# A change to a kernel

A Trainium2 kernel in raw Bass. Each change is traced through the code before it is run; then its result is given, and at the end why.

## The inputs

From the reference program:

~~~python
D_MODEL = 1024
BATCH = 1
SEQ = 1024
DEPTH = 1
DEC_BATCH = 1
DEC_SEQ = 32
PAST_LEN = 1024
CHUNK = 64
HEAD_DIM = 64
H_A = 8
H_B = 8
KV_B = 2
G_B = H_B // KV_B
H_IDX = 8
D_IDX = 64
TOPK_MAX = 256
LEFT_CHUNKS = 8
A_WIN = LEFT_CHUNKS * CHUNK
REL_CLIP = 128
N_BUCKETS = 32
T5_MAX_DIST = 128
D_FF = -(-8 * D_MODEL // (3 * 256)) * 256
Q_BLOCK = 128
EPS = 1e-6
NEG = -1e30
WA = H_A * HEAD_DIM
WB = H_B * HEAD_DIM
WKVB = KV_B * HEAD_DIM
SPLITS = [WA, WA, WA, WB, WKVB, WKVB, H_IDX * D_IDX, D_IDX, H_IDX]
D_IN = sum(SPLITS)
IDX_SCALE = (H_IDX ** -0.5) * (D_IDX ** -0.5)
kernel_name = 'hybrid_chunkband_dsa_stream_step'
_drawn_inputs = setup_inputs
def setup_inputs(seed: int = 0) -> dict:
    key = jax.random.key(seed)
    ks = jax.random.split(key, 24)
    def nrm(k, shape, s):
        return jax.random.normal(k, shape, jnp.float32) * s
    a_cache = min(A_WIN, PAST_LEN)
    return {
        'x_prompt': nrm(ks[0], (BATCH, SEQ, D_MODEL), 1.0),
        'x_sample': nrm(ks[1], (DEC_BATCH, DEC_SEQ, D_MODEL), 1.0),
        'cache_a_k': nrm(ks[2], (DEPTH, DEC_BATCH, a_cache, H_A, HEAD_DIM), 1.0),
        'cache_a_v': nrm(ks[3], (DEPTH, DEC_BATCH, a_cache, H_A, HEAD_DIM), 1.0),
        'cache_b_k': nrm(ks[4], (DEPTH, DEC_BATCH, PAST_LEN, KV_B, HEAD_DIM), 1.0),
        'cache_b_v': nrm(ks[5], (DEPTH, DEC_BATCH, PAST_LEN, KV_B, HEAD_DIM), 1.0),
        'cache_b_kidx': nrm(ks[6], (DEPTH, DEC_BATCH, PAST_LEN, D_IDX), 1.0),
        'c_prompt': nrm(ks[7], (BATCH, D_MODEL), 1.0),
        'c_sample': nrm(ks[8], (DEC_BATCH, D_MODEL), 1.0),
        'w_ada': nrm(ks[9], (DEPTH, D_MODEL, 6 * D_MODEL), 0.3 * D_MODEL ** -0.5),
        'b_ada': nrm(ks[10], (DEPTH, 6 * D_MODEL), 0.01),
        'g_mix_pre': 1.0 + nrm(ks[11], (DEPTH, D_MODEL), 0.01),
        'g_mix_post': 1.0 + nrm(ks[12], (DEPTH, D_MODEL), 0.01),
        'w_in': nrm(ks[13], (DEPTH, D_MODEL, D_IN), D_MODEL ** -0.5),
        'w_out': nrm(ks[14], (DEPTH, WA + WB, D_MODEL), (WA + WB) ** -0.5),
        'rel_bias_a': nrm(ks[15], (DEPTH, H_A, 2 * REL_CLIP + 1), 0.5),
        't5_bias': nrm(ks[16], (N_BUCKETS, H_B), 0.5),
        'g_ffn_pre': 1.0 + nrm(ks[17], (DEPTH, D_MODEL), 0.01),
        'g_ffn_post': 1.0 + nrm(ks[18], (DEPTH, D_MODEL), 0.01),
        'w_gate': nrm(ks[19], (DEPTH, D_MODEL, D_FF), D_MODEL ** -0.5),
        'w_up': nrm(ks[20], (DEPTH, D_MODEL, D_FF), D_MODEL ** -0.5),
        'w_down': nrm(ks[21], (DEPTH, D_FF, D_MODEL), D_FF ** -0.5),
    }
def setup_inputs(seed=0):
    import zlib
    import numpy as np
    out = dict(_drawn_inputs(seed))
    spreads = {}
    factors = {'g_mix_pre': 3.063, 'g_mix_post': 8.0, 'g_ffn_pre': 8.0, 'g_ffn_post': 8.0}
    for name, (base, spread) in spreads.items():
        noise = np.random.default_rng([zlib.crc32(name.encode()), seed]).standard_normal(out[name].shape)
        drawn = base * np.exp(spread * noise) if base else spread * noise
        out[name] = __import__('jax').numpy.asarray(drawn.astype(out[name].dtype))
    for name, factor in factors.items():
        out[name] = (out[name] * factor).astype(out[name].dtype)
    return out
~~~

## The kernel

This version passes the check below. Parts that the changes do not touch are left out, as marked.

~~~python
import math
from contextlib import ExitStack
import numpy as np
import concourse.bass as bass
from concourse import mybir
F32 = mybir.dt.float32
I32 = mybir.dt.int32
ALU = mybir.AluOpType
ACT = mybir.ActivationFunctionType
AX = mybir.AxisListType
P = 128
D = 1024
KT = D // P
SEQ, DEC, PAST = 1024, 32, 1024
NT = SEQ // P + 1
SAMPLE = NT - 1
NTOK = SEQ + DEC
CHUNK, HD, HEADS = 64, 64, 8
# ... lines 19 to 22 left out
DFF = 2816
FT = DFF // P
DIN = 2888
EPS = 1e-6
BIG = 1e30
IDX_SCALE = (8 ** -0.5) * (64 ** -0.5)
NAT_W = 840
STRIP_A, STRIP_B = 768, 384
# ... lines 31 to 37 stand in the diff
R_LO, R_HI, R_MID, R_CNT, R_P, R_NP = 376, 384, 392, 400, 408, 416
R_NM, R_SUM, R_RINV = 424, 440, 456
R_SSM, R_RM, R_SSY, R_RY, R_SSF, R_RF = 472, 484, 496, 508, 520, 532
R_HALF, R_NSURE, R_NEED, R_TMP = 544, 545, 546, 548
R_M01 = 560
QA, QB, QI = 1024, 5248, 9472
KA, KB, KI = 13696, 17920, 20032
# ... lines 45 to 47 left out
HT = 36840
X = 45288
def rows_of(t):
    return DEC if t == SAMPLE else P
def first_key(t):
    return max(0, P * t - WIN)
def width_a(t):
    return WIN + DEC if t == SAMPLE else P * (t + 1) - first_key(t)
def width_b(t):
    return PAST + DEC if t == SAMPLE else P * (t + 1)
def score_at(t):
    return X + sum(width_b(s) for s in range(2, t))
def pieces(lo, hi, step):
    out = []
    while lo < hi:
        e = min(hi, (lo // step + 1) * step)
        out.append((lo, e))
        lo = e
    return out
def ring_plan(width, lag_ot, lag_w):
    units = [(t, h) for t in range(NT) for h in range(HEADS)]
    last = len(units) + 24
    plan = []
    for s in range(last):
# ... lines 72 to 75 left out
            items += [("T", u, b, min(4, blocks - b)) for b in range(0, blocks, 4)]
        for t in range(NT):
            if s == 8 * t + 8 + lag_ot:
                items.append(("O", t))
            if lag_w and s in (8 * t + 8 + lag_w, 8 * t + 9 + lag_w):
                items.append(("W", t, s - (8 * t + 8 + lag_w)))
        plan.append(items)
# ... lines 83 to 89 stand in the diff
        d_strip_b = nc.dram_tensor("scratch_strip_b", [HEADS, P, STRIP_B], F32, kind="Internal").ap()
        d_y = nc.dram_tensor("scratch_y", [NTOK, D], F32, kind="Internal").ap()
# ... lines 92 to 106 stand in the diff
        transposed(**S)
# ... lines 108 to 117 stand in the diff
    x_in = [sem(f"x_in{i}") for i in range(5)]
    ada_in = [sem(f"ada_in{i}") for i in range(3)]
    wnat_in = ctx.wnat_in = sem("wnat_in")
    silu_done, ada_mm, ada_row = sem("silu_done"), sem("ada_mm"), sem("ada_row")
    ss_zero, ss_done, var_done, rstd_done, xn_done = (sem(n) for n in (
        "ss_zero", "ss_done", "var_done", "rstd_done", "xn_done"))
    ident_done, strip_mm, strip_done, strip_out = (sem(n) for n in (
        "ident_done", "strip_mm", "strip_done", "strip_out"))
    ada_out, mod_in, mod_done = sem("ada_out"), sem("mod_in"), sem("mod_done")
    x_at = [KA + D * t for t in range(NT)]
    tab_a, strip_a, tab_b, hot_b, strip_b = (CA + 7168, HT + 6144, CA + 7456, CA + 7472, HT + 6912)
    junk = X + 6144
    def x_sem(t):
        return x_in[4 if t == SAMPLE else t // 2]
    with nc.Block() as block:
        @block.sync
        def _(sp):
            sp.dma_start(T3(R_C, 2, KT)[:, 0, :], ins["c_prompt"][0].rearrange("(p t) -> p t", t=KT)).then_inc(c_in, 16)
            sp.dma_start(T3(R_C, 2, KT)[:, 1, :], ins["c_sample"][0].rearrange("(p t) -> p t", t=KT)).then_inc(c_in, 16)
            xp = ins["x_prompt"][0].rearrange("(t p) d -> p t d", p=P)
            for c in range(12):
                if c >= 3:
                    sp.wait_ge(ada_mm, c - 2)
                sp.dma_start(T3(QA + 4096 * (c % 3), KT, 512), w_ada[:, :, 512 * c:512 * c + 512]).then_inc(ada_in[c % 3], 16)
                if c == 1:
                    sp.dma_start(T(HT, 6 * D, 2), ins["b_ada"][0].partition_broadcast(2)).then_inc(b_in, 16)
                if 2 <= c < 6:
                    i = c - 2
                    sp.dma_start(T3(x_at[2 * i], 2, D), xp[:, 2 * i:2 * i + 2, :]).then_inc(x_in[i], 16)
                if c == 6:
                    sp.dma_start(T(x_at[SAMPLE], D, DEC), ins["x_sample"][0]).then_inc(x_in[4], 16)
            w_in = ins["w_in"][0].rearrange("(t p) n -> p t n", p=P)
# ... lines 150 to 180 left out
        def _(act):
# ... lines 182 to 184 left out
            for t in range(NT):
# ... lines 186 to 189 left out
                nc.scalar.activation(T(junk, D, r), T(x_at[t], D, r), ACT.Square,
                                     accum_out=T(R_SS + t, 1, r)).then_inc(ss_done, 1)
        @block.tensor
        def _(pe):
# ... lines 194 to 197 left out
            for c in range(12):
# ... lines 199 to 202 left out
                for k in range(KT):
                    mm = nc.tensor.matmul(B(c % 2, 512, 2), T3(R_SC, KT, 2)[:, k, :], w[:, k, :],
# ... lines 205 to 207 left out
        def _(dve):
            nc.vector.memset(T(R_SS, NT), 1.0).then_inc(ss_zero, 1)
            dve.wait_ge(tab_in, 48)
            tab = T(tab_a, 2 * REL + 1, HEADS)
            nc.vector.tensor_scalar(T(strip_a, 511, HEADS), view(tab, [[0, 511]], 2 * REL), -1.0, None, ALU.mult).then_inc(strip_done, 1)
            nc.vector.tensor_scalar(T(strip_a + 511, 257, HEADS), view(tab, [[-1, 257]], 2 * REL), -1.0, None, ALU.mult).then_inc(strip_done, 1)
            dve.wait_ge(strip_mm, 1)
            nc.vector.tensor_scalar(T(strip_b, STRIP_B, HEADS), B(7, STRIP_B, HEADS), -1.0, None, ALU.mult).then_inc(strip_done, 1)
            dve.wait_ge(b_in, 16)
            def ada_rows(c):
                dve.wait_ge(ada_mm, c + 1)
                nc.vector.tensor_tensor(T(X + 512 * c, 512, 2), B(c % 2, 512, 2), T(HT + 512 * c, 512, 2), ALU.add).then_inc(ada_row, 1)
            for c in range(8):
                ada_rows(c)
            dve.wait_ge(ss_done, NT)
            nc.vector.tensor_scalar(T(R_RSTD, NT), T(R_SS, NT), 1.0 / D, EPS, ALU.mult, ALU.add).then_inc(var_done, 1)
            dve.wait_ge(rstd_done, 1)
            for t in range(NT):
                r = rows_of(t)
                nc.vector.tensor_scalar(T(x_at[t], D, r), T(x_at[t], D, r), T(R_RSTD + t, 1, r), None, ALU.mult).then_inc(xn_done, 1)
# ... lines 228 to 230 left out
            for i in range(2):
                for c in range(2):
                    nc.vector.scalar_tensor_tensor(T(R_SCALE + 16 * i + 8 * c, KT), T(R_MOD + 32 * i + 16 + 8 * c, KT), 1.0,
                                                   T(R_G + 8 * i, KT), ALU.add, ALU.mult).then_inc(mod_done, 1)
def turn_pe(nc, pe, turned, ht_act, ht_dve, x_at, T, B, ident):
    for j in range(17):
        if j >= 4:
            pe.wait_ge(ht_dve if j % 2 else ht_act, (j - 4) // 2 + 1)
# ... lines 239 to 248 stand in the diff
        scale = T(R_SCALE + 16 * mod + 8 * cond + ct, 1)
        shift = T(R_MOD + 32 * mod + 8 * cond + ct, 1)
        if odd:
            return nc.vector.tensor_scalar(out, src, scale, shift, ALU.mult, ALU.add)
        return nc.scalar.activation(out, src, ACT.Identity, bias=shift, scale=scale)
    for j in range(odd, 17, 2):
# ... lines 255 to 264 stand in the diff
    nat_mm, nat_act, nat_dve, wi_done = sem("nat_mm"), sem("nat_act"), sem("nat_dve"), sem("wi_done")
    doubled = sem("doubled")
    k_turned, k_act, k_dve, stored = sem("k_turned"), sem("k_act"), sem("k_dve"), sem("stored_nat")
    wb_in = ctx.wb_in = [sem(f"wb_in{i}") for i in range(4)]
# ... lines 269 to 274 stand in the diff
        def _(sp):
            for m in range(4):
# ... lines 277 to 283 stand in the diff
            wn = T3(CA, KT, NAT_W)
            for t in range(NT):
                r = rows_of(t)
                b0 = 0 if t % 2 else 6
                if t >= 2:
                    pe.wait_ge(nat_dve, t - 1)
                    pe.wait_ge(nat_act, t - 1)
                for bank, lo, n in ((b0, 0, 512), (b0 + 1, 512, NAT_W - 512)):
                    for k in range(KT):
                        mm = nc.tensor.matmul(B(bank, n, r), T(HT + NTOK * k + P * t, r), wn[:, k, lo:lo + n],
                                              start=(k == 0), stop=(k == KT - 1))
                mm.then_inc(nat_mm, 1)
            pe.wait_ge(doubled, 2 * NT)
            for j, (which, dst, t0, n) in enumerate(k_units):
                if j >= 4:
                    pe.wait_ge(k_dve if j % 2 else k_act, (j - 4) // 2 + 1)
                for i in range(n):
                    r = rows_of(t0 + i)
                    mm = nc.tensor.transpose(B(2 + j % 4, r, c0=P * i), T(twice + 384 * (t0 + i) + P * which, P, r), ident[0:r, 0:r])
                mm.then_inc(k_turned, 1)
        def k_read(eng, odd, done):
            for j in range(odd, len(k_units), 2):
                col, dst, t0, n = k_units[j]
                w = DEC if t0 == SAMPLE else P * n
                eng.wait_ge(k_turned, j + 1)
                copy = nc.vector.tensor_copy if odd else nc.scalar.copy
# ... lines 310 to 316 stand in the diff
                nc.scalar.copy(T(NAT + NAT_W * t + 512, NAT_W - 512, r), B(1 if t % 2 else 7, NAT_W - 512, r)).then_inc(nat_act, 1)
# ... lines 318 to 324 stand in the diff
                nc.vector.tensor_copy(T(NAT + NAT_W * t, 512, r), B(0 if t % 2 else 6, 512, r)).then_inc(nat_dve, 1)
                dve.wait_ge(nat_act, t + 1)
                to = T(twice + 384 * t, 1, r)
                nc.vector.tensor_copy(view(to, [[P, 2], [HD, 2], [1, HD]]),
                                      view(T(NAT + NAT_W * t + N_KB, 1, r), [[HD, 2], [0, 2], [1, HD]])).then_inc(doubled, 1)
                nc.vector.tensor_copy(view(to, [[HD, 2], [1, HD]], 256),
                                      view(T(NAT + NAT_W * t + N_KI, 1, r), [[0, 2], [1, HD]])).then_inc(doubled, 1)
            dve.wait_ge(nat_act, NT)
            nc.vector.tensor_scalar(T3(R_WI, NT, HEADS)[:, 0:SAMPLE, :], view(T(NAT + N_WI, 1), [[NAT_W, SAMPLE], [1, HEADS]]),
                                    IDX_SCALE, None, ALU.mult).then_inc(wi_done, 1)
            nc.vector.tensor_scalar(T(R_WI + HEADS * SAMPLE, HEADS, DEC), T(NAT + NAT_W * SAMPLE + N_WI, HEADS, DEC),
                                    IDX_SCALE, None, ALU.mult).then_inc(wi_done, 1)
            k_read(dve, 1, k_dve)
        @block.gpsimd
        def _(pool):
            pool.wait_ge(nat_dve, NT)
            pool.wait_ge(nat_act, NT)
            nat = T3(NAT, NT, NAT_W)
            small = nat[0:DEC, SAMPLE, :]
            def flat(ap, heads=True):
                return ap[0, 0].rearrange("s h d -> s (h d)") if heads else ap[0, 0]
            for dst, src in (
                (flat(outs["b_k_p"]).rearrange("(t p) c -> p t c", p=P), nat[:, 0:SAMPLE, N_KB:N_KB + 128]),
                (flat(outs["b_v_p"]).rearrange("(t p) c -> p t c", p=P), nat[:, 0:SAMPLE, N_VB:N_VB + 128]),
                (flat(outs["b_i_p"], False).rearrange("(t p) c -> p t c", p=P), nat[:, 0:SAMPLE, N_KI:N_KI + HD]),
                (flat(outs["a_v_p"]).rearrange("(t p) c -> p t c", p=P), nat[:, 4:SAMPLE, 0:512]),
                (flat(outs["b_k_s"]), small[:, N_KB:N_KB + 128]),
                (flat(outs["b_v_s"]), small[:, N_VB:N_VB + 128]),
# ... lines 353 to 360 left out
M_DST = [KA, QA, QB, QI]
WB = X
def load_wb(nc, sp, ins, m, T3):
    w_in = ins["w_in"][0].rearrange("(t p) n -> p t n", p=P)
    col = M_SRC[m // 4] + P * (m % 4)
    return sp.dma_start(T3(WB + D * (m % 4), KT, P), w_in[:, :, col:col + P])
def transposed(ctx, nc, ins, outs, sem, T, T3, B, view, ident, **_):
# ... lines 368 to 375 left out
    with nc.Block() as block:
# ... lines 377 to 392 left out
        def _(pe):
            for m in range(16):
# ... lines 395 to 399 left out
                for i, (lo, n) in enumerate(((0, 512), (512, 512), (SEQ, DEC))):
                    for k in range(KT):
                        mm = nc.tensor.matmul(B(3 * (m % 2) + i, n), w[:, k, :], T(HT + NTOK * k + lo, n),
                                              start=(k == 0), stop=(k == KT - 1))
                mm.then_inc(proj_mm, 1)
                if m < len(aux):
                    kind, a, half = aux[m]
                    if m >= 2:
                        pe.wait_ge(aux_read, m - 1)
                    bank = 6 + m % 2
                    if kind == "ka":
                        pe.wait_ge(ka_in, 16)
                        for i in range(4):
                            mm = nc.tensor.transpose(B(bank, P, c0=P * i), T(kat + 512 * i + P * a, P), ident)
                    elif kind in ("kb", "ki"):
                        pe.wait_ge(*((kb_in, 64) if kind == "kb" else (ki_in, 32)))
                        for i in range(4):
                            at = kbt + 256 * (4 * half + i) + P * a if kind == "kb" else kit + P * (4 * half + i)
                            mm = nc.tensor.transpose(B(bank, P, c0=P * i), T(at, P), ident)
                    else:
# ... lines 420 to 422 left out
                        for c in range(4):
                            mm = nc.tensor.transpose(B(bank, P, r, c0=P * c), T(KA + NTOK * c + P * a, r), ident)
                    mm.then_inc(aux_turned, 1)
        @block.scalar
        def _(act):
            for m in range(16):
                scale = -HD ** -0.5 if 4 <= m < 12 else 1.0
                dst = M_DST[m // 4] + NTOK * (m % 4)
# ... lines 431 to 434 left out
        def _(dve):
            for m in range(16):
                scale = -HD ** -0.5 if 4 <= m < 12 else 1.0
                dst = M_DST[m // 4] + NTOK * (m % 4)
                dve.wait_ge(proj_mm, m + 1)
                nc.vector.tensor_scalar(T(dst + 512, 512), B(3 * (m % 2) + 1, 512), scale, None, ALU.mult).then_inc(proj_dve, 1)
                if m < len(aux):
                    kind, a, half = aux[m]
                    dve.wait_ge(aux_turned, m + 1)
                    bank = 6 + m % 2
# ... lines 445 to 457 left out
    ctx.v_in = sem("v_in")
    return ctx.v_in
BIAS_A, BIAS_B = HT, HT + 5120
def indexer(ctx, nc, ins, outs, sem, T, T3, B, view, ident, d_strip_a, d_strip_b, **_):
# ... lines 462 to 465 left out
    def bank(u):
        return 3 * (u % 2)
    with nc.Block() as block:
# ... lines 469 to 483 left out
        def _(pe):
            for u, (t, h) in enumerate(units):
                r, p0 = rows_of(t), HD * (h % 2)
# ... lines 487 to 489 left out
                for lo, hi in pieces(0, width_b(t), 512):
                    k = T((KI if t < SAMPLE else KIC if lo < PAST else KI + SEQ - PAST) + lo, hi - lo, HD, p0)
                    mm = nc.tensor.matmul(B(bank(u), hi - lo, r, c0=lo), q, k, start=True, stop=True)
# ... lines 493 to 522 left out
W_OUT = [KA + D * i for i in range(4)] + [CA + D * i for i in range(4)]
XB, G1, G1S, MB, JUNK = [HT, HT + 1024], HT + 2048, HT + 3072, HT + 4096, HT + 7168
ONAT = X + 7392
SCR = [X + 5280, X + 5280 + 1056]
def attention(band, ctx, nc, ins, outs, sem, T, T3, B, view, ident, d_ada, d_y, **_):
# ... lines 528 to 553 left out
        p0 = HD * (h % 2)
# ... lines 555 to 578 left out
    g1_done, ssm_done, varm, rm_done, m_scaled, y_done, ssy_done = (sem(f"{x}_{n}") for x in (
        "g1_done", "ssm", "varm", "rm", "m_scaled", "y_done", "ssy"))
    y_out = [sem(f"y_out{i}_{n}") for i in range(2)]
    bis = sem(f"bis_{n}")
    with nc.Block() as block:
# ... lines 584 to 600 left out
        def _(pe):
# ... lines 602 to 616 left out
            for s in range(steps):
# ... lines 618 to 633 left out
                for j, it in enumerate(plan[s]):
# ... lines 635 to 638 left out
                    if it[0] == "T":
# ... lines 640 to 643 left out
                        for i in range(nb):
                            k = block_rows(t, b0 + i)
                            mm = nc.tensor.transpose(B(bank, r, k, c0=P * i), T(pbuf[u % 3] + P * (b0 + i), k, r), ident[0:r, 0:r])
# ... lines 647 to 650 left out
                    elif it[0] == "O":
# ... lines 652 to 654 left out
                        for c in range(4):
                            mm = nc.tensor.transpose(B(bank, r, c0=P * c), T(ONAT + P * c, P, r), ident[0:r, 0:r])
                        mm.then_inc(ring_mm, 1)
                    else:
                        _, t, half = it
# ... lines 660 to 662 left out
                        for c in range(8):
                            o = T((QA if c < 4 else QB) + NTOK * (c % 4) + P * t, r)
                            mm = nc.tensor.matmul(B(bank, 512, r), o, T(W_OUT[c] + 512 * half, 512), start=(c == 0), stop=(c == 7))
# ... lines 666 to 668 left out
        def read_item(eng, name, q):
            it = items[q]
            bank = 4 + q % 2
            eng.wait_ge(ring_mm, q + 1)
            copy = nc.scalar.copy if name == "a" else nc.vector.tensor_copy
            done = ring_act if name == "a" else ring_dve
            if it[0] == "T":
# ... lines 676 to 683 left out
                dst, src = T(pts[i % 4], 512), B(bank, 512)
# ... lines 685 to 694 left out
            else:
                _, t, half = it
# ... lines 697 to 730 left out
        def _(dve):
# ... lines 732 to 736 left out
            def bisect(i, part):
                lo, hi, mid, cnt, p, np_ = (T(a, 7) for a in (R_LO, R_HI, R_MID, R_CNT, R_P, R_NP))
# ... lines 739 to 771 left out
            for s in range(steps):
# ... lines 773 to 789 left out
                for t in range(NT):
                    r = rows_of(t)
                    if s == 8 * t + 8 + 3:
# ... lines 793 to 798 left out
                        nc.vector.tensor_tensor(T3(ONAT, 8, HD, r), B(6 + t % 2, 512, r).rearrange("p (h d) -> p h d", h=8),
                                                view(T(R_RINV + 8 * (t % 2), 1, r), [[1, 8], [0, HD]]), ALU.mult).then_inc(o_read, 1)
                    if not band and s == 8 * t + 8 + 11:
                        dve.wait_ge(ssm_done, t + 1)
                        nc.vector.tensor_scalar(T(R_RM + t, 1, r), T(R_SSM + t, 1, r), 1.0 / D, EPS, ALU.mult, ALU.add).then_inc(varm, 1)
                        dve.wait_ge(rm_done, t + 1)
                        nc.vector.scalar_tensor_tensor(T(MB, D, r), T(MB, D, r), T(R_RM + t, 1, r), T(G1 if t < SAMPLE else G1S, D, r),
                                                       ALU.mult, ALU.mult).then_inc(m_scaled, 1)
# ... lines 807 to 812 left out
                elif s % 8 == 4 and s // 8 + 4 <= SAMPLE:
                    select(s // 8 + 4)
        @block.gpsimd
        def _(pool):
            if band:
                return
            for t in range(NT):
                r = rows_of(t)
# ... lines 821 to 823 left out
                pool.wait_ge(xb_in[t % 2], 16 * (t // 2 + 1))
                nc.gpsimd.tensor_tensor(T(XB[t % 2], D, r), T(XB[t % 2], D, r), T(MB, D, r), ALU.add).then_inc(y_done, 1)
                pool.wait_ge(y_done, t + 1)
                pool.wait_ge(ssy_done, t + 1)
                pool.dma_start(d_y[P * t:P * t + r, :], T(XB[t % 2], D, r)).then_inc(y_out[t % 2], 16)
            pool.wait_ge(y_out[0], 16 * (NT // 2 + 1))
# ... lines 830 to 854 stand in the diff
            nc.gpsimd.tensor_tensor(T(R_RY, SAMPLE), T(R_RY, SAMPLE), view(T(R_HALF, 1), [[0, SAMPLE]]), ALU.pow).then_inc(ry_done, 1)
            nc.gpsimd.tensor_tensor(T(R_RY + SAMPLE, 1, DEC), T(R_RY + SAMPLE, 1, DEC), T(R_HALF, 1, DEC), ALU.pow).then_inc(ry_done, 1)
# ... lines 857 to 866 stand in the diff
            nc.vector.tensor_scalar(T(R_RY + SAMPLE, 1, DEC), T(R_SSY + SAMPLE, 1, DEC), 1.0 / D, EPS, ALU.mult, ALU.add).then_inc(vary, 1)
            dve.wait_ge(ry_done, 2)
# ... lines 869 to 1005 stand in the diff
            for t in range(NT):
                r = rows_of(t)
# ... lines 1008 to 1014 stand in the diff
            for t in range(NT):
                r = rows_of(t)
# ... lines 1017 to 1028 stand in the diff
                dve.wait_ge(ssf_done, t + 1)
                nc.vector.tensor_scalar(T(R_RF + t, 1, r), T(R_SSF + t, 1, r), 1.0 / D, EPS, ALU.mult, ALU.add).then_inc(varf, 1)
# ... lines 1031 to 1037 stand in the diff
            for t in range(NT):
                r = rows_of(t)
                pool.wait_ge(varf, t + 1)
# ... lines 1041 to 1047 stand in the diff
    for m in range(STRIP_B):
        rel = m - 255
        n = abs(rel)
        big = exact + int(np.float32(math.log(max(n, 1) / exact)) / np.float32(math.log(128 / exact)) * (half - exact)) if n >= exact else 0
        hot[(half if rel > 0 else 0) + (n if n < exact else min(big, half - 1)), m] += 1.0
        hot[half - 1, m] -= 1.0
    return hot
INPUTS = ["x_prompt", "x_sample", "cache_a_k", "cache_a_v", "cache_b_k", "cache_b_v", "cache_b_kidx",
          "c_prompt", "c_sample", "w_ada", "b_ada", "g_mix_pre", "g_mix_post", "w_in", "w_out", "rel_bias_a",
          "t5_bias", "g_ffn_pre", "g_ffn_post", "w_gate", "w_up", "w_down"]
OUTPUTS = [("y_p", (1, SEQ, D)), ("y_s", (1, DEC, D)),
           ("a_k_p", (1, 1, WIN, 8, HD)), ("a_v_p", (1, 1, WIN, 8, HD)),
           ("b_k_p", (1, 1, SEQ, 2, HD)), ("b_v_p", (1, 1, SEQ, 2, HD)), ("b_i_p", (1, 1, SEQ, HD)),
           ("a_k_s", (1, 1, WIN, 8, HD)), ("a_v_s", (1, 1, WIN, 8, HD)),
           ("b_k_s", (1, 1, DEC, 2, HD)), ("b_v_s", (1, 1, DEC, 2, HD)), ("b_i_s", (1, 1, DEC, HD))]
def kernel(**inputs):
# ... lines 1064 to 1068 left out
    ins = {k: nc.dram_tensor(f"in_{k}", a.shape, mybir.dt.from_np(a.dtype), kind="ExternalInput").ap() for k, a in arrays.items()}
    outs = {k: nc.dram_tensor(f"out_{k}", shape, F32, kind="ExternalOutput").ap() for k, shape in OUTPUTS}
    build(nc, ins, outs)
    r = run_bass_kernel_spmd(nc, [{f"in_{k}": a for k, a in arrays.items()}], core_ids=[0])
    return tuple(r.results[0][f"out_{k}"] for k, _ in OUTPUTS)
~~~

## The check

Each version is built for the chip and then run in the instruction-level simulator with its race detector on. The run must end, and the outputs must be finite and agree with the reference within bounds. A version can fail by a data race, a semaphore race, a deadlock, NaN or inf, wrong values, a read of memory that it has not written, or a refusal by the build. The simulator fills memory that was never written with NaN and refuses most reads of bytes that still belong to an earlier tile.

## Change 1, to the kernel above

~~~diff
--- before.py
+++ after.py
@@ -31,7 +31,8 @@
 BISECTIONS = 24
 C_QA, C_KA, C_VA, C_QB, C_KB, C_VB, C_QI, C_KI = 0, 512, 1024, 1536, 2048, 2176, 2304, 2816
 N_VA, N_KB, N_VB, N_KI, N_WI = 0, 512, 640, 768, 832
-ARENA = 53200
+FR = mybir.dt.float32r
+SMALL, ARENA = 1024, 53200
 IDENT = 0
 R_C, R_SC, R_SS, R_RSTD = 128, 144, 160, 176
 R_MOD, R_G, R_SCALE, R_WI = 192, 256, 272, 304
@@ -83,7 +84,9 @@
     return units, plan
 def build(nc, ins, outs):
     with ExitStack() as ctx:
-        arena = ctx.enter_context(nc.sbuf_tensor("arena", [P, ARENA], F32))
+        small = ctx.enter_context(nc.sbuf_tensor("small", [P, SMALL], F32))
+        mixer = ExitStack()
+        arena = mixer.enter_context(nc.sbuf_tensor("arena", [P, ARENA - SMALL], F32))
         ps = ctx.enter_context(nc.psum_tensor("ps", [P, 4096], F32))
         d_ada = nc.dram_tensor("scratch_ada", [2, 6 * D], F32, kind="Internal").ap()
         d_strip_a = nc.dram_tensor("scratch_strip_a", [HEADS, P, STRIP_A], F32, kind="Internal").ap()
@@ -92,15 +95,17 @@
         def sem(name):
             return ctx.enter_context(nc.semaphore(name))
         def T(off, n, rows=P, p0=0):
-            return arena[p0:p0 + rows, off:off + n]
+            if off < SMALL:
+                return small[p0:p0 + rows, off:off + n]
+            return arena[p0:p0 + rows, off - SMALL:off - SMALL + n]
         def T3(off, a, b, rows=P, p0=0):
-            return arena[p0:p0 + rows, off:off + a * b].rearrange("p (a b) -> p a b", a=a)
+            return T(off, a * b, rows, p0).rearrange("p (a b) -> p a b", a=a)
         def B(bank, n, rows=P, p0=0, c0=0):
             return ps[p0:p0 + rows, bank * 512 + c0:bank * 512 + c0 + n]
         def view(ap, dims, shift=0):
             return bass.AP(ap.tensor, ap.offset + shift, [ap.ap[0]] + dims)
         ident = T(IDENT, P)
-        S = dict(ctx=ctx, nc=nc, ins=ins, outs=outs, arena=arena, ps=ps, sem=sem, T=T, T3=T3, B=B,
+        S = dict(ctx=ctx, nc=nc, ins=ins, outs=outs, ps=ps, sem=sem, T=T, T3=T3, B=B,
                  view=view, ident=ident, d_ada=d_ada, d_strip_a=d_strip_a, d_strip_b=d_strip_b, d_y=d_y)
         conditioning(**S)
         natural(**S)
@@ -108,10 +113,13 @@
         indexer(**S)
         attention(band=True, **S)
         attention(band=False, **S)
-        ffn_input(**S)
-        gate_up(**S)
-        down(**S)
-        result(**S)
+        mixer.close()
+        with nc.sbuf_tensor("hidden", [P, FT * NTOK], F32) as hidden:
+            with (nc.sbuf_tensor("h_hi", [P, KT * NTOK], FR) as h_hi, nc.sbuf_tensor("h_lo", [P, KT * NTOK], FR) as h_lo):
+                ffn_input(hidden=hidden, h_hi=h_hi, h_lo=h_lo, **S)
+                gate_up(hidden=hidden, h_hi=h_hi, h_lo=h_lo, **S)
+            down(hidden=hidden, **S)
+            result(hidden=hidden, **S)
 def conditioning(ctx, nc, ins, outs, sem, T, T3, B, view, ident, d_ada, d_strip_a, d_strip_b, **_):
     w_ada = ins["w_ada"][0].rearrange("(p t) n -> p t n", t=KT)
     c_in, b_in, tab_in = sem("c_in"), sem("b_in"), sem("tab_in")
@@ -239,10 +247,10 @@
         if j < 16:
             ct, half = j // 2, j % 2
             for i in range(4):
-                mm = nc.tensor.transpose(B(2 + j % 4, P, c0=P * i), T(x_at[4 * half + i] + P * ct, P), ident)
+                mm = nc.tensor.transpose(B(2 + j % 4, P, c0=P * i), x_at(4 * half + i, P * ct), ident)
         else:
             for ct in range(KT):
-                mm = nc.tensor.transpose(B(2 + j % 4, DEC, c0=DEC * ct), T(x_at[SAMPLE] + P * ct, P, DEC), ident[0:DEC, 0:DEC])
+                mm = nc.tensor.transpose(B(2 + j % 4, DEC, c0=DEC * ct), x_at(SAMPLE, P * ct), ident[0:DEC, 0:DEC])
         mm.then_inc(turned, 1)
 def turn_read(nc, eng, odd, turned, done, dest, mod, T, B):
     def one(out, src, cond, ct):
@@ -255,10 +263,10 @@
         eng.wait_ge(turned, j + 1)
         if j < 16:
             ct, half = j // 2, j % 2
-            one(T(dest + NTOK * ct + 512 * half, 512), B(2 + j % 4, 512), 0, ct).then_inc(done, 1)
+            one(dest(ct, 512 * half, 512), B(2 + j % 4, 512), 0, ct).then_inc(done, 1)
         else:
             for ct in range(KT):
-                one(T(dest + NTOK * ct + SEQ, DEC), B(2 + j % 4, DEC, c0=DEC * ct), 1, ct).then_inc(done, 1)
+                one(dest(ct, SEQ, DEC), B(2 + j % 4, DEC, c0=DEC * ct), 1, ct).then_inc(done, 1)
 HT_ACT, HT_DVE = 8 + KT, 8
 def natural(ctx, nc, ins, outs, sem, T, T3, B, view, ident, **_):
     turned, ht_act, ht_dve = sem("turned"), sem("ht_act"), sem("ht_dve")
@@ -269,6 +277,8 @@
     x_at = [KA + D * t for t in range(NT)]
     k_units = [(i, d, t0, n) for i, d in ((0, KB), (1, KB + NTOK), (2, KI))
                for t0, n in ((0, 4), (4, 4), (SAMPLE, 1))]
+    def ht_at(ct, lo, n):
+        return T(HT + NTOK * ct + lo, n)
     twice = X + 4096
     with nc.Block() as block:
         @block.sync
@@ -277,7 +287,7 @@
                 load_wb(nc, sp, ins, m, T3).then_inc(wb_in[m % 4], 16)
         @block.tensor
         def _(pe):
-            turn_pe(nc, pe, turned, ht_act, ht_dve, x_at, T, B, ident)
+            turn_pe(nc, pe, turned, ht_act, ht_dve, lambda t, c: T(KA + D * t + c, P, rows_of(t)), T, B, ident)
             pe.wait_ge(ht_act, HT_ACT)
             pe.wait_ge(ht_dve, HT_DVE)
             pe.wait_ge(ctx.wnat_in, 48)
@@ -310,7 +320,7 @@
                 copy(T(dst + P * t0, w), B(2 + j % 4, w)).then_inc(done, 1)
         @block.scalar
         def _(act):
-            turn_read(nc, act, 0, turned, ht_act, HT, 0, T, B)
+            turn_read(nc, act, 0, turned, ht_act, ht_at, 0, T, B)
             for t in range(NT):
                 r = rows_of(t)
                 act.wait_ge(nat_mm, t + 1)
@@ -318,7 +328,7 @@
             k_read(act, 0, k_act)
         @block.vector
         def _(dve):
-            turn_read(nc, dve, 1, turned, ht_dve, HT, 0, T, B)
+            turn_read(nc, dve, 1, turned, ht_dve, ht_at, 0, T, B)
             for t in range(NT):
                 r = rows_of(t)
                 dve.wait_ge(nat_mm, t + 1)
@@ -830,25 +840,26 @@
             pool.wait_ge(y_out[1], 16 * (NT // 2))
 def ps_cols(B, col, n, r):
     return B(0, n, r, c0=col)
-H2 = QA
-WG = H2 + KT * NTOK
-GU = WG + 4 * 2048
-YT = GU + FT * NTOK
-SG = 50112
-WD = YT
-WG_BUFS = 2
-def ffn_input(ctx, nc, ins, outs, sem, T, T3, B, view, ident, d_y, **_):
+NCH = 3
+CH = NTOK // NCH
+TERMS = ((0, 0), (0, 1), (1, 0))
+def ffn_input(ctx, nc, ins, outs, sem, T, T3, B, view, ident, d_y, hidden, h_hi, h_lo, **_):
     y_in = [sem(f"y_in{i}") for i in range(3)]
     vary, ry_done, yn_done = sem("vary"), sem("ry_done"), sem("yn_done")
-    turned, h2_act, h2_dve = sem("turned2"), sem("h2_act"), sem("h2_dve")
-    y_at = [YT + D * t for t in range(NT)]
+    turned, h2_act, h2_dve, cut_hi, cut_lo = (sem(x) for x in ("turned2", "h2_act", "h2_dve", "cut_hi_h", "cut_lo_h"))
+    h2 = D * NT
+    def y_at(t, c=0, n=D):
+        return hidden[0:rows_of(t), D * t + c:D * t + c + n]
+    def h_at(ct, lo, n):
+        return hidden[:, h2 + NTOK * ct + lo:h2 + NTOK * ct + lo + n]
     with nc.Block() as block:
         @block.sync
         def _(sp):
             yp = d_y[0:SEQ, :].rearrange("(t p) d -> p t d", p=P)
+            yt = hidden[:, 0:SEQ // P * D].rearrange("p (t d) -> p t d", d=D)
             for i in range(2):
-                sp.dma_start(T3(y_at[4 * i], 4, D), yp[:, 4 * i:4 * i + 4, :]).then_inc(y_in[i], 16)
-            sp.dma_start(T(y_at[SAMPLE], D, DEC), d_y[SEQ:NTOK, :]).then_inc(y_in[2], 16)
+                sp.dma_start(yt[:, 4 * i:4 * i + 4, :], yp[:, 4 * i:4 * i + 4, :]).then_inc(y_in[i], 16)
+            sp.dma_start(y_at(SAMPLE), d_y[SEQ:NTOK, :]).then_inc(y_in[2], 16)
         @block.gpsimd
         def _(pool):
             pool.wait_ge(vary, 2)
@@ -857,10 +868,14 @@
         @block.tensor
         def _(pe):
             pe.wait_ge(yn_done, NT)
-            turn_pe(nc, pe, turned, h2_act, h2_dve, y_at, T, B, ident)
+            turn_pe(nc, pe, turned, h2_act, h2_dve, lambda t, c: y_at(t, c, P), T, B, ident)
         @block.scalar
         def _(act):
-            turn_read(nc, act, 0, turned, h2_act, H2, 1, T, B)
+            turn_read(nc, act, 0, turned, h2_act, h_at, 1, T, B)
+            act.wait_ge(h2_act, HT_ACT)
+            act.wait_ge(h2_dve, HT_DVE)
+            for ct in range(KT):
+                nc.scalar.copy(h_hi[:, NTOK * ct:NTOK * (ct + 1)], h_at(ct, 0, NTOK)).then_inc(cut_hi, 1)
         @block.vector
         def _(dve):
             nc.vector.tensor_scalar(T(R_RY, SAMPLE), T(R_SSY, SAMPLE), 1.0 / D, EPS, ALU.mult, ALU.add).then_inc(vary, 1)
@@ -869,137 +884,169 @@
             for t in range(NT):
                 r = rows_of(t)
                 dve.wait_ge(y_in[2 if t == SAMPLE else t // 4], 16)
-                nc.vector.tensor_scalar(T(y_at[t], D, r), T(y_at[t], D, r), T(R_RY + t, 1, r), None, ALU.mult).then_inc(yn_done, 1)
-            turn_read(nc, dve, 1, turned, h2_dve, H2, 1, T, B)
-CHUNKS = ((0, 512), (512, 512), (SEQ, DEC))
-def gate_up(ctx, nc, ins, outs, sem, T, T3, B, view, ident, arena, **_):
-    wg_in = [sem(f"wg_in{i}") for i in range(2)]
-    gate_mm, up_mm, silu_done, gu_done = sem("gate_mm"), sem("up_mm"), sem("silu_ffn"), sem("gu_done")
-    w_gate = ins["w_gate"][0].rearrange("(t p) n -> p t n", p=P)
-    w_up = ins["w_up"][0].rearrange("(t p) n -> p t n", p=P)
-    sg = [SG, SG + NTOK]
-    with nc.Block() as block:
+                nc.vector.tensor_scalar(y_at(t), y_at(t), T(R_RY + t, 1, r), None, ALU.mult).then_inc(yn_done, 1)
+            turn_read(nc, dve, 1, turned, h2_dve, h_at, 1, T, B)
+            for ct in range(KT):
+                dve.wait_ge(cut_hi, ct + 1)
+                cols = slice(NTOK * ct, NTOK * (ct + 1))
+                nc.vector.tensor_tensor(h_lo[:, cols], h_at(ct, 0, NTOK), h_hi[:, cols].bitcast(F32), ALU.subtract).then_inc(cut_lo, 1)
+def gate_up(ctx, nc, ins, outs, sem, T, T3, B, view, ident, hidden, h_hi, h_lo, **_):
+    w_in = [sem("w_gate_in"), sem("w_up_in")]
+    cut_hi, cut_lo = [sem("gate_hi"), sem("up_hi")], [sem("gate_lo"), sem("up_lo")]
+    mm_done = [sem("gate_mm"), sem("up_mm")]
+    silu_done, gu_done = sem("silu_ffn"), sem("gu_done")
+    w_dram = [ins[x][0].rearrange("(t p) n -> p t n", p=P) for x in ("w_gate", "w_up")]
+    with ExitStack() as own:
+        raw = [own.enter_context(nc.sbuf_tensor(f"gu_raw{i}", [P, D], F32)) for i in range(2)]
+        cut = [[own.enter_context(nc.sbuf_tensor(f"gu_{x}{i}", [P, D], FR)) for x in ("hi", "lo")] for i in range(2)]
+        sg = own.enter_context(nc.sbuf_tensor("silu_gate", [P, NTOK], F32))
+        block = own.enter_context(nc.Block())
         @block.sync
         def _(sp):
-            def load(f, e):
-                for i, w in enumerate((w_gate, w_up)):
-                    sp.dma_start(T3(WG + 2048 * e + 1024 * i, KT, P), w[:, :, bass.ds(f * P, P)]).then_inc(wg_in[e], 16)
-            load(0, 0)
-            load(1, 1)
-            with sp.Fori(1, FT // 2) as i:
-                for e in range(2):
-                    sp.wait_ge(up_mm, 2 * i - 1 + e)
-                    load(2 * i + e, e)
-        def pe_tile(pe, e, before):
-            for i, (bank0, done) in enumerate(((0, gate_mm), (3, up_mm))):
-                if before is not None:
-                    pe.wait_ge((silu_done, gu_done)[i], before[i])
-                for c, (lo, n) in enumerate(CHUNKS):
-                    for k in range(KT):
-                        mm = nc.tensor.matmul(B(bank0 + c, n), T3(WG + 2048 * e + 1024 * i, KT, P)[:, k, :], T(H2 + NTOK * k + lo, n),
-                                              start=(k == 0), stop=(k == KT - 1))
-                mm.then_inc(done, 1)
+            def load(i, f):
+                sp.dma_start(raw[i][:, :].rearrange("p (t n) -> p t n", t=KT), w_dram[i][:, :, bass.ds(f * P, P)]).then_inc(w_in[i], 16)
+            for i in range(2):
+                load(i, 0)
+            with sp.Fori(1, FT) as f:
+                for i in range(2):
+                    sp.wait_ge(cut_lo[i], f)
+                    load(i, f)
         @block.tensor
         def _(pe):
-            pe.wait_ge(wg_in[0], 32)
-            pe_tile(pe, 0, None)
-            pe.wait_ge(wg_in[1], 32)
-            pe_tile(pe, 1, (1, 1))
-            with pe.Fori(1, FT // 2) as i:
-                for e in range(2):
-                    pe.wait_ge(wg_in[e], 32 * i + 32)
-                    pe_tile(pe, e, (2 * i + e, 2 * i + e))
+            def tile(f, peeled):
+                for i in range(2):
+                    pe.wait_ge(cut_lo[i], f + 1)
+                    if not peeled:
+                        pe.wait_ge((silu_done, gu_done)[i], f)
+                    for c in range(NCH):
+                        for k in range(KT):
+                            for n, (a, b) in enumerate(TERMS):
+                                h = (h_hi, h_lo)[b]
+                                mm = nc.tensor.matmul(B(3 * i + c, CH), cut[i][a][:, P * k:P * k + P],
+                                                      h[:, NTOK * k + CH * c:NTOK * k + CH * (c + 1)],
+                                                      start=(k == 0 and n == 0), stop=(k == KT - 1 and n == 2))
+                    mm.then_inc(mm_done[i], 1)
+            tile(0, True)
+            with pe.Fori(1, FT) as f:
+                tile(f, False)
         @block.scalar
         def _(act):
-            def tile(e, f, peeled):
-                act.wait_ge(gate_mm, f + 1)
+            def cut_weights(i, f, peeled):
+                act.wait_ge(w_in[i], 16 * f + 16)
                 if not peeled:
-                    act.wait_ge(gu_done, f - 1)
-                nc.scalar.activation(T(sg[e], SEQ), B(0, SEQ), ACT.Silu)
-                nc.scalar.activation(T(sg[e] + SEQ, DEC), B(2, DEC), ACT.Silu).then_inc(silu_done, 1)
-            tile(0, 0, True)
-            tile(1, 1, True)
-            with act.Fori(1, FT // 2) as i:
-                for e in range(2):
-                    tile(e, 2 * i + e, False)
+                    act.wait_ge(mm_done[i], f)
+                nc.scalar.copy(cut[i][0][:, :], raw[i][:, :]).then_inc(cut_hi[i], 1)
+            def silu(f, peeled):
+                act.wait_ge(mm_done[0], f + 1)
+                if not peeled:
+                    act.wait_ge(gu_done, f)
+                for c in range(NCH):
+                    a = nc.scalar.activation(sg[:, CH * c:CH * (c + 1)], B(c, CH), ACT.Silu)
+                a.then_inc(silu_done, 1)
+            cut_weights(0, 0, True)
+            cut_weights(1, 0, True)
+            silu(0, True)
+            with act.Fori(1, FT) as f:
+                cut_weights(0, f, False)
+                cut_weights(1, f, False)
+                silu(f, False)
         @block.vector
         def _(dve):
-            def tile(e, f):
+            def cut_weights(i, f, peeled):
+                dve.wait_ge(cut_hi[i], f + 1)
+                nc.vector.tensor_tensor(cut[i][1][:, :], raw[i][:, :], cut[i][0][:, :].bitcast(F32), ALU.subtract).then_inc(cut_lo[i], 1)
+            def product(f):
                 dve.wait_ge(silu_done, f + 1)
-                dve.wait_ge(up_mm, f + 1)
-                nc.vector.tensor_tensor(arena[:, bass.ds(GU + f * NTOK, SEQ)], T(sg[e], SEQ), B(3, SEQ), ALU.mult)
-                nc.vector.tensor_tensor(arena[:, bass.ds(GU + SEQ + f * NTOK, DEC)], T(sg[e] + SEQ, DEC), B(5, DEC), ALU.mult).then_inc(gu_done, 1)
-            with dve.Fori(0, FT // 2) as i:
-                for e in range(2):
-                    tile(e, 2 * i + e)
-def down(ctx, nc, ins, outs, sem, T, T3, B, view, ident, arena, **_):
-    wd_in = [sem(f"wd_in{i}") for i in range(2)]
-    dn_mm, dn_act, dn_dve = sem("dn_mm"), sem("dn_act"), sem("dn_dve")
-    w_down = ins["w_down"][0].rearrange("(t p) n -> p t n", p=P)
-    wd = [WD, WD + FT * P]
-    with nc.Block() as block:
+                dve.wait_ge(mm_done[1], f + 1)
+                for c in range(NCH):
+                    a = nc.vector.tensor_tensor(hidden[:, bass.ds(f * NTOK + CH * c, CH)], sg[:, CH * c:CH * (c + 1)], B(3 + c, CH), ALU.mult)
+                a.then_inc(gu_done, 1)
+            cut_weights(0, 0, True)
+            cut_weights(1, 0, True)
+            with dve.Fori(1, FT) as f:
+                cut_weights(0, f, False)
+                product(f - 1)
+                cut_weights(1, f, False)
+            product(FT - 1)
+def down(ctx, nc, ins, outs, sem, T, T3, B, view, ident, hidden, **_):
+    groups = ((0, 1), (1, 2), (2, 4), (4, 7), (7, 12), (12, 17), (17, FT))
+    wd_in = [sem(f"wd_in{i}") for i in range(len(groups))]
+    cut_hi, cut_lo, slab_mm = sem("slab_hi"), sem("slab_lo"), sem("slab_mm")
+    dn_read = [sem("dn_read_low"), sem("dn_read_high")]
+    with ExitStack() as own:
+        wd = own.enter_context(nc.sbuf_tensor("w_down_all", [P, FT * D], F32))
+        w_cut = [[own.enter_context(nc.sbuf_tensor(f"wd_{x}{i}", [P, D], FR)) for x in ("hi", "lo")] for i in range(2)]
+        a_cut = [[own.enter_context(nc.sbuf_tensor(f"a_{x}{i}", [P, CH], FR)) for x in ("hi", "lo")] for i in range(2)]
+        block = own.enter_context(nc.Block())
+        def a_src(k, c):
+            return hidden[:, bass.ds(c * CH + NTOK * k, CH)]
         @block.sync
         def _(sp):
-            for e in range(2):
-                sp.dma_start(T3(wd[e], FT, P), w_down[:, :, P * e:P * e + P]).then_inc(wd_in[e], 16)
-            with sp.Fori(1, KT // 2) as i:
-                for e in range(2):
-                    sp.wait_ge(dn_mm, 2 * i - 1 + e)
-                    sp.dma_start(T3(wd[e], FT, P), w_down[:, :, bass.ds((2 * i + e) * P, P)]).then_inc(wd_in[e], 16)
-        def pe_tile(pe, e):
-            for c, (lo, n) in enumerate(CHUNKS):
-                for k in range(FT):
-                    mm = nc.tensor.matmul(B(3 * e + c, n), T3(wd[e], FT, P)[:, k, :], T(GU + NTOK * k + lo, n),
-                                          start=(k == 0), stop=(k == FT - 1))
-            mm.then_inc(dn_mm, 1)
+            for i, (a, b) in enumerate(groups):
+                sp.dma_start(wd[:, D * a:D * b].rearrange("p (k n) -> p k n", n=D),
+                             ins["w_down"][0][P * a:P * b, :].rearrange("(k p) n -> p k n", p=P)).then_inc(wd_in[i], 16)
         @block.tensor
         def _(pe):
-            for e in range(2):
-                pe.wait_ge(wd_in[e], 16)
-                pe_tile(pe, e)
-            with pe.Fori(1, KT // 2) as i:
-                for e in range(2):
-                    pe.wait_ge(wd_in[e], 16 * i + 16)
-                    pe.wait_ge(dn_act, 4 * i - 2 + 2 * e)
-                    pe.wait_ge(dn_dve, 2 * i - 1 + e)
-                    pe_tile(pe, e)
+            with pe.Fori(0, NCH) as c:
+                for k in range(FT):
+                    pe.wait_ge(cut_lo, c * FT + (k + 1))
+                    for m in range(KT):
+                        if k == 0 and m % 4 == 0:
+                            pe.wait_ge(dn_read[m // 4], c * 4)
+                        for n, (a, b) in enumerate(TERMS):
+                            mm = nc.tensor.matmul(B(m, CH), w_cut[k % 2][a][:, P * m:P * m + P], a_cut[k % 2][b][:, :],
+                                                  start=(k == 0 and n == 0), stop=(k == FT - 1 and n == 2))
+                    mm.then_inc(slab_mm, 1)
         @block.scalar
         def _(act):
-            with act.Fori(0, KT // 2) as i:
-                for e in range(2):
-                    act.wait_ge(dn_mm, 2 * i + e + 1)
-                    nc.scalar.copy(arena[:, bass.ds(H2 + (2 * i + e) * NTOK, 512)], B(3 * e, 512)).then_inc(dn_act, 1)
-                    nc.scalar.copy(arena[:, bass.ds(H2 + SEQ + (2 * i + e) * NTOK, DEC)], B(3 * e + 2, DEC)).then_inc(dn_act, 1)
+            with act.Fori(0, NCH) as c:
+                for k in range(FT):
+                    act.wait_ge(wd_in[next(i for i, (a, b) in enumerate(groups) if a <= k < b)], 16)
+                    act.wait_ge(slab_mm, c * FT + max(k - 1, 0))
+                    nc.scalar.copy(w_cut[k % 2][0][:, :], wd[:, D * k:D * k + D]).then_inc(cut_hi, 1)
+                    nc.scalar.copy(a_cut[k % 2][0][:, :], a_src(k, c)).then_inc(cut_hi, 1)
         @block.vector
         def _(dve):
-            with dve.Fori(0, KT // 2) as i:
-                for e in range(2):
-                    dve.wait_ge(dn_mm, 2 * i + e + 1)
-                    nc.vector.tensor_copy(arena[:, bass.ds(H2 + 512 + (2 * i + e) * NTOK, 512)], B(3 * e + 1, 512)).then_inc(dn_dve, 1)
-def result(ctx, nc, ins, outs, sem, T, T3, B, view, ident, d_ada, d_y, **_):
+            with dve.Fori(0, NCH) as c:
+                for k in range(FT):
+                    dve.wait_ge(cut_hi, c * (2 * FT) + (2 * k + 2))
+                    nc.vector.tensor_tensor(a_cut[k % 2][1][:, :], a_src(k, c), a_cut[k % 2][0][:, :].bitcast(F32), ALU.subtract)
+                    nc.vector.tensor_tensor(w_cut[k % 2][1][:, :], wd[:, D * k:D * k + D], w_cut[k % 2][0][:, :].bitcast(F32),
+                                            ALU.subtract).then_inc(cut_lo, 1)
+                dve.wait_ge(slab_mm, c * FT + FT)
+                for m in range(KT):
+                    nc.vector.tensor_scalar(hidden[:, bass.ds(c * CH + NTOK * m, CH)], B(m, CH), 1.0, None,
+                                            ALU.mult).then_inc(dn_read[m // 4], 1)
+def result(ctx, nc, ins, outs, sem, T, T3, B, view, ident, d_ada, d_y, hidden, **_):
     y_in = [sem(f"yr_in{i}") for i in range(3)]
     g_in, g_done, f_turned, ssf_done, varf, rf_done, f_scaled, y_done, y_out = (sem(x) for x in (
         "g2_in", "g2_done", "f_turned", "ssf", "varf", "rf", "f_scaled", "yf_done", "yf_out"))
+    GU = KT * NTOK
     y_at = [GU + D * t for t in range(NT)]
-    G2, G2S, GP = GU + 9216, GU + 10240, GU + 11264
-    junk, fs = [GU + 12288, GU + 13312], [GU + 14336, GU + 15360, GU + 16384]
+    own = ExitStack()
+    more = own.enter_context(nc.sbuf_tensor("result_work", [P, 8 * D], F32))
+    G2, G2S, GP, junk, fs = 0, D, 2 * D, (3 * D, 4 * D), (5 * D, 6 * D, 7 * D)
+    def R(off, n, rows=P):
+        return more[0:rows, off:off + n]
+    def Y(off, n, rows=P):
+        return hidden[0:rows, off:off + n]
     def bank(t):
         return 2 * (t % 4)
     with nc.Block() as block:
         @block.sync
         def _(sp):
-            sp.dma_start(T(G2, D), d_ada[0, 5 * D:6 * D].partition_broadcast(P)).then_inc(g_in, 16)
-            sp.dma_start(T(G2S, D, DEC), d_ada[1, 5 * D:6 * D].partition_broadcast(DEC)).then_inc(g_in, 16)
-            sp.dma_start(T(GP, D), ins["g_ffn_post"][0].partition_broadcast(P)).then_inc(g_in, 16)
+            sp.dma_start(R(G2, D), d_ada[0, 5 * D:6 * D].partition_broadcast(P)).then_inc(g_in, 16)
+            sp.dma_start(R(G2S, D, DEC), d_ada[1, 5 * D:6 * D].partition_broadcast(DEC)).then_inc(g_in, 16)
+            sp.dma_start(R(GP, D), ins["g_ffn_post"][0].partition_broadcast(P)).then_inc(g_in, 16)
             yp = d_y[0:SEQ, :].rearrange("(t p) d -> p t d", p=P)
             for i in range(2):
-                sp.dma_start(T3(y_at[4 * i], 4, D), yp[:, 4 * i:4 * i + 4, :]).then_inc(y_in[i], 16)
-            sp.dma_start(T(y_at[SAMPLE], D, DEC), d_y[SEQ:NTOK, :]).then_inc(y_in[2], 16)
+                sp.dma_start(Y(y_at[4 * i], 4 * D).rearrange("p (t d) -> p t d", d=D), yp[:, 4 * i:4 * i + 4, :]).then_inc(y_in[i], 16)
+            sp.dma_start(Y(y_at[SAMPLE], D, DEC), d_y[SEQ:NTOK, :]).then_inc(y_in[2], 16)
             for t in range(NT):
                 r = rows_of(t)
                 sp.wait_ge(y_done, t + 1)
                 dst = outs["y_p"][0][P * t:P * t + P, :] if t < SAMPLE else outs["y_s"][0]
-                sp.dma_start(dst, T(y_at[t], D, r)).then_inc(y_out, 16)
+                sp.dma_start(dst, Y(y_at[t], D, r)).then_inc(y_out, 16)
             sp.wait_ge(y_out, 16 * NT)
         @block.tensor
         def _(pe):
@@ -1008,7 +1055,7 @@
                 if t >= 4:
                     pe.wait_ge(f_scaled, t - 3)
                 for c in range(KT):
-                    mm = nc.tensor.transpose(B(bank(t) + c // 4, P, r, c0=P * (c % 4)), T(H2 + NTOK * c + P * t, r), ident)
+                    mm = nc.tensor.transpose(B(bank(t) + c // 4, P, r, c0=P * (c % 4)), Y(NTOK * c + P * t, r), ident)
                 mm.then_inc(f_turned, 1)
         @block.scalar
         def _(act):
@@ -1017,12 +1064,12 @@
                 act.wait_ge(f_turned, t + 1)
                 if t >= 2:
                     act.wait_ge(ssf_done, t - 1)
-                nc.scalar.activation(T(junk[t % 2], D, r), B(bank(t), D, r), ACT.Square, accum_out=T(R_SSF + t, 1, r)).then_inc(ssf_done, 1)
+                nc.scalar.activation(R(junk[t % 2], D, r), B(bank(t), D, r), ACT.Square, accum_out=T(R_SSF + t, 1, r)).then_inc(ssf_done, 1)
         @block.vector
         def _(dve):
             dve.wait_ge(g_in, 48)
-            nc.vector.tensor_tensor(T(G2, D), T(G2, D), T(GP, D), ALU.mult).then_inc(g_done, 1)
-            nc.vector.tensor_tensor(T(G2S, D, DEC), T(G2S, D, DEC), T(GP, D, DEC), ALU.mult).then_inc(g_done, 1)
+            nc.vector.tensor_tensor(R(G2, D), R(G2, D), R(GP, D), ALU.mult).then_inc(g_done, 1)
+            nc.vector.tensor_tensor(R(G2S, D, DEC), R(G2S, D, DEC), R(GP, D, DEC), ALU.mult).then_inc(g_done, 1)
             dve.wait_ge(g_done, 2)
             for t in range(NT):
                 r = rows_of(t)
@@ -1031,7 +1078,7 @@
                 dve.wait_ge(rf_done, t + 1)
                 if t >= 3:
                     dve.wait_ge(y_done, t - 2)
-                nc.vector.scalar_tensor_tensor(T(fs[t % 3], D, r), B(bank(t), D, r), T(R_RF + t, 1, r), T(G2 if t < SAMPLE else G2S, D, r),
+                nc.vector.scalar_tensor_tensor(R(fs[t % 3], D, r), B(bank(t), D, r), T(R_RF + t, 1, r), R(G2 if t < SAMPLE else G2S, D, r),
                                                ALU.mult, ALU.mult).then_inc(f_scaled, 1)
         @block.gpsimd
         def _(pool):
@@ -1041,7 +1088,8 @@
                 nc.gpsimd.tensor_tensor(T(R_RF + t, 1, r), T(R_RF + t, 1, r), T(R_HALF, 1, r), ALU.pow).then_inc(rf_done, 1)
                 pool.wait_ge(f_scaled, t + 1)
                 pool.wait_ge(y_in[2 if t == SAMPLE else t // 4], 16)
-                nc.gpsimd.tensor_tensor(T(y_at[t], D, r), T(y_at[t], D, r), T(fs[t % 3], D, r), ALU.add).then_inc(y_done, 1)
+                nc.gpsimd.tensor_tensor(Y(y_at[t], D, r), Y(y_at[t], D, r), R(fs[t % 3], D, r), ALU.add).then_inc(y_done, 1)
+    own.close()
 def t5_onehot():
     half, exact = BUCKETS // 2, BUCKETS // 4
     hot = np.zeros((BUCKETS, STRIP_B), np.float32)
~~~

### Trace

1. The hunks in order.
   - Constants: SMALL = 1024 and dtype FR are added.
   - build: `arena` splits into `small` (columns 0..1023) and `arena` (the rest). `mixer.close()` frees the arena, then `hidden`, `h_hi` and `h_lo` are allocated.
   - T/T3: they route by `off < SMALL`; `arena` leaves S.
   - turn_pe/turn_read: `x_at` and `dest` become functions. natural passes a lambda and `ht_at`.
   - ffn_input: y and h live in `hidden`, and cuts go to `h_hi`/`h_lo`.
   - gate_up: one tile per f, float32r in three terms, banks 0-5, new semaphores.
   - down: loop over 3 token chunks, 22 slabs, banks 0-7.
   - result: works in `hidden` and `result_work`.

2. Space. The mixer phase needs 4096 + 52176*4 = 212800 B, the same as the old arena. gate_up needs 4096 + 22*1056*4 (92928) + 2*33792 + 8192 + 16384 + 4224 = 193408. down needs 4096 + 92928 + 90112 + 16384 + 4*1408 = 209152, which is below the 212800 already accepted. By then h_hi and h_lo are closed. result needs 97024 + 32768. Everything fits.

3. Could a T slice be cut at the split? The printed offsets below 1024 end with R_M01 = 560, and QA = 1024 takes the arena branch with column 0. `view` keeps `ap.tensor` and `ap.ap[0]`, so the row step follows the chosen tensor. The width used at R_M01 is left out. The next named region starts at 1024, so an overrun would have collided with QA earlier. No printed access crosses the split.

4. Is `arena` still wanted by a callee? Only gate_up and down named it, and both drop it. `hidden` is passed by keyword and is absent from S, so no duplicate keyword arises.

5. natural. The lambda gives T(KA + D*t + c, P, rows_of(t)). For t = 8 it has 32 rows, as before. `ht_at(ct, SEQ, DEC)` equals the old HT + NTOK*ct + SEQ. Addresses are unchanged.

6. ffn_input. y occupies hidden 0..9215, and h2 = 9216 runs to 17663 of 23232. The DMA for t = 8 fills 32 rows, and `y_at(8)` reads those 32 rows. PE waits `yn_done` 9.
   - Is h fully written before the cut? ACT increments h2_act for j = 0,2,...,14 (8) and 8 times at j = 16, making 16 = HT_ACT. DVE makes 8 = HT_DVE. `act.wait_ge(h2_act, HT_ACT)` and the h2_dve wait precede the copies.
   - DVE then waits `cut_hi, ct + 1`, which also orders its reads behind ACT's writes. All 1056 columns are written: 512 + 512 + 32.

7. Operand legality. The float32r matmul operands are written by ACT copy and DVE subtract into FR tensors, and both operands of each matmul are FR. DVE reads the high part through a same-width bitcast, and its SBUF inputs all start at partition 0, so the different-quadrant hazard does not arise. Output is CH = 352 fp32 = 1408 B, inside one 2 KiB bank. The Trainium skill does not say how float32r rounds. TERMS keep hi*hi, hi*lo and lo*hi, so the part dropped is lo*lo.

8. gate_up loads. load(i,0) gives w_in[i] = 16. At f, SP waits `cut_lo[i] >= f`. DVE's low cut f-1 follows ACT's high cut, so both readers of raw[i] are finished. ACT waits 16f+16: 32 at f = 1, 352 at f = 21. Each load is issued after the previous one's full count was consumed, so increments cannot mix.

9. Cut slots. ACT overwrites cut[i][0] at f after `mm_done[i] >= f`, which is PE having finished tile f-1. DVE's low write follows `cut_hi[i] >= f+1`, so it inherits that. PE waits `cut_lo[i] >= f+1`. Weight slice k holds rows 128k+p, matching h columns NTOK*k.

10. Does the loop lock up?
    - f = 0: cuts are made, PE sets mm_done to (1,1), silu(0) sets silu_done = 1.
    - f = 1: ACT cut 0 needs mm_done[0] >= 1 and cut 1 needs mm_done[1] >= 1. DVE cuts 0, then product(0) needs silu_done 1 and mm_done[1] 1 and gives gu_done = 1, then cuts 1. PE gate waits cut_lo[0] 2, silu_done 1; up waits cut_lo[1] 2, gu_done 1. silu(1) waits mm_done[0] 2, gu_done 1.
    - f = 11: ACT needs mm_done[1] >= 11. PE's up tile 10 needs gu_done 10, given by product(9), which DVE ran in trip 10 before its cut 1. No cycle.
    - f = 21: the same, then product(21) needs silu_done 22 and mm_done[1] 22, both reached.

11. PSUM and sg. PE rewrites banks 0-2 after silu_done >= f and banks 3-5 after gu_done >= f. silu reads only banks 0-2 and product only 3-5. sg is rewritten after gu_done >= f. The signals sit on the third instruction of each group; ACT and DVE are strict FIFO queues, so the earlier two precede. Product f writes hidden[1056f..], whose old y/h data is dead after the previous block. The last column is 23231.

12. down, slots. Let g = 22c + k. ACT waits slab_mm >= 22c + max(k-1,0).
    - Slot g%2 was last read by slab g-2, which needs slab_mm >= g-1. At k = 2, c = 0 the wait is 1, exactly enough. At k = 0, c = 1 it is 22, stricter than 21. 22 is even, so parity carries over.
    - DVE waits cut_hi >= 44c + 2k + 2: 2 first, 88 at c = 1, k = 21, 132 last. PE waits cut_lo >= g+1.
    - DVE's low writes stand behind ACT's slab wait. The a_cut subtract carries no increment, but the w_cut one behind it in the FIFO does.

13. down, weights. The groups cover 0..22 without a gap, each with its own semaphore at 16. Only ACT waits on wd_in; DVE reads wd behind cut_hi. Each k looks up its own group.

14. down, in-place outputs. Does DVE's write to hidden[c*352 + 1056m] destroy later activations? It is issued after slab_mm >= 22(c+1), when every read of chunk c is done. ACT's next reads are at chunk c+1 columns, disjoint. PE's next start=True on banks 0-3 waits dn_read[0] >= 4c and on banks 4-7 dn_read[1] >= 4c (4 at c = 1, 8 at c = 2). Its cut_lo wait also stands behind all eight DVE reads. Each bank has one accumulation group: start only at k = 0, n = 0, stop at k = 21, n = 2.

15. down, liveness. DVE's wait for 22(c+1) depends on PE's k = 21, whose low cut DVE already issued. ACT at the next k = 0 needs the same count. No cycle. Each loop uses many register-built values (22 offsets and 22 waits on ACT). The Trainium skill does not say how many registers can be held, so a build risk stays open.

16. result. The down output fills hidden 0..8447, and y sits at 8448..17663, whose products are dead. PE transposes read Y(NTOK*c + P*t, r), fully written across the three chunks. `result_work` takes eight D-wide regions, the last ending at 8192, all written before they are read. g_in 48 and the y_in and y_done waits stand, and `own.close()` comes after the block.

17. Weighing. No fault in memory, counts or liveness was found. The riskiest new access is DVE's in-place write of `hidden` in down, closed by `dve.wait_ge(slab_mm, c * FT + FT)` and the disjoint chunk columns. What remains is register use in the long loop bodies and float32r precision. The forecast is a pass.

Verdict before the run: it passes the check (chance of passing: 82 in 100).

### Result

The version passed the check.

## Why change 1 passed

A near version failed with a data race:

~~~text
RaceCondition: Single-core race (core 0)
WRITE(wd_hi0) without proper synchronization with prior op READ(wd_hi0) which is PE instruction #6426, but this WRITE is only synchronized with PE instructions through #6424.
Prior Instruction I-8534 :  PE Matmult out=[dt.float32@ps_set:[[4096, 128], [1, 352]]] in=[dt.float32r@a_lo0_set:[[352, 128], [1, 352]], dt.float32r@wd_hi0_set:[[1024, 128], [1, 128]]] start_tensor_calc=False stop_tensor_calc=False tile_size=(128, 128) tile_position=(0, 0) 
Current Instruction I-8594 : ACT TensorCopy wait:S[wd_in0]>=16 out=[dt.float32r@wd_hi0_set:[[1024, 128], [1, 1024]]] in=[dt.float32@w_down_all_set:[[22528, 128], [1, 1024]]]  update:S[slab_hi]++1
~~~

From that version to this one:

~~~diff
--- before.py
+++ after.py
@@ -1003,6 +1003,5 @@
                 for k in range(FT):
                     act.wait_ge(wd_in[next(i for i, (a, b) in enumerate(groups) if a <= k < b)], 16)
-                    if k >= 2:
-                        act.wait_ge(slab_mm, c * FT + (k - 1))
+                    act.wait_ge(slab_mm, c * FT + max(k - 1, 0))
                     nc.scalar.copy(w_cut[k % 2][0][:, :], wd[:, D * k:D * k + D]).then_inc(cut_hi, 1)
                     nc.scalar.copy(a_cut[k % 2][0][:, :], a_src(k, c)).then_inc(cut_hi, 1)
~~~

`down` reuses two slots per operand, `w_cut[k % 2]` and `a_cut[k % 2]`, and the reuse crosses from one token chunk to the next. The line that keeps it right is `act.wait_ge(slab_mm, c * FT + max(k - 1, 0))`.

At c = 1, k = 0, slot 0 was last read by PE for k = 20 of chunk 0. That slab is finished at slab_mm 21, and the wait asks for 22. At c = 1, k = 1, slot 1 was last read for k = 21, finished at 22; the wait asks for exactly 22. From k = 2 it asks for 22c + k - 1, also exact.

The near version waited only under `if k >= 2:`. ACT's latest wait before the next chunk was then 20, at k = 21, which does not cover k = 20. Its message fits: the ACT write of `wd_hi0` carries `wd_in0`, the semaphore of k = 0 alone, and the prior PE read takes `wd_hi0` with `a_lo0` and neither starts nor stops a group. The slab is likely k = 20; which chunk border is not named. k = 1 had the same gap (not run separately).

The rule comes from the message and the code: a write to a slot must be ordered after the other engine's last read of it. The loads in `wd_in` never repeat and give no such order.

On a chip. No chip run of this version is shown, and a pass in the simulator leaves that open.

The trace in hindsight. The forecast was right. Step 12 decided it: it asks who last read slot g%2, and finds that k = 0, c = 1 waits for 22 where 21 is needed. That is the kind of border, from one chunk to the next, where the near version raced. It does not work out k = 1, c = 1, where the need is 22 and the wait is 22, so the general claim holds there with nothing to spare.

The space sums 193408 and 209152, the waits 88 and 132, and the h2_act count of 16 recount as written.

Step 3 rests partly on a guess about left-out uses of R_M01. The pass settles, for the build and simulator, step 15's register doubt and step 7's doubt about float32r precision under this check.

To carry over. When a double-buffered loop is nested in an outer loop, test the slot-release wait at the first two inner trips of the second outer trip. Unless another wait or a barrier orders the border between outer trips, a guard that skips those trips is sound only for the first outer trip.
